# A change to a kernel

A Trainium2 kernel in raw Bass. Each change is traced through the code before it is run; then its result is given, and at the end why.

## The inputs

From the reference program:

~~~python
D_MODEL = 1024
BATCH = 1
SEQ = 512
DEPTH = 2
N_META = 16
HG_HEADS = 8
HG_KDIM = 128
HG_VDIM = 128
HG_WIDTH = HG_HEADS * HG_VDIM
HG_QK_WIDTH = HG_HEADS * HG_KDIM
CHUNK = 16
AT_HEADS = 8
AT_HEAD_DIM = 64
AT_WIDTH = AT_HEADS * 2 * AT_HEAD_DIM
MIX_WIDTH = HG_WIDTH + AT_WIDTH
Q_BLOCK = 128
ROPE_THETA = 10000.0
NORM_EPS = 1e-6
F_FLOOR = 1e-30
IN_COLS = (HG_QK_WIDTH, HG_QK_WIDTH, HG_QK_WIDTH, HG_WIDTH, HG_WIDTH,
           AT_WIDTH, AT_WIDTH, AT_WIDTH, AT_WIDTH)
IN_WIDTH = 9216
kernel_name = "hymba_hgrn2_diffattn_encoder"
_drawn_inputs = setup_inputs
def setup_inputs(seed: int = 0) -> dict:
    key = jax.random.key(seed)
    ks = jax.random.split(key, 10)
    f32 = jnp.float32
    return {
        "x": jax.random.normal(ks[0], (BATCH, SEQ, D_MODEL), f32),
        "meta_tokens": jax.random.normal(ks[1], (N_META, D_MODEL), f32),
        "norm_g": 1.0 + 0.02 * jax.random.normal(ks[2], (DEPTH, D_MODEL), f32),
        "w_in": jax.random.normal(ks[3], (DEPTH, D_MODEL, IN_WIDTH), f32) * D_MODEL ** -0.5,
        "hg_lb_logits": jax.random.normal(ks[4], (DEPTH, 2, HG_QK_WIDTH), f32),
        "hg_norm_g": 1.0 + 0.02 * jax.random.normal(ks[5], (DEPTH, HG_VDIM), f32),
        "diff_lambda": 0.1 * jax.random.normal(ks[6], (DEPTH, 4, AT_HEAD_DIM), f32),
        "diff_subln_g": 1.0 + 0.02 * jax.random.normal(ks[7], (DEPTH, 2 * AT_HEAD_DIM), f32),
        "w_out": jax.random.normal(ks[8], (DEPTH, MIX_WIDTH, D_MODEL), f32) * MIX_WIDTH ** -0.5,
        "final_norm_g": 1.0 + 0.02 * jax.random.normal(ks[9], (D_MODEL,), f32),
    }
def setup_inputs(seed=0):
    import zlib
    import numpy as np
    out = dict(_drawn_inputs(seed))
    spreads = {}
    factors = {'hg_norm_g': 4.737, 'diff_subln_g': 6.23, 'final_norm_g': 2.855}
    for name, (base, spread) in spreads.items():
        noise = np.random.default_rng([zlib.crc32(name.encode()), seed]).standard_normal(out[name].shape)
        drawn = base * np.exp(spread * noise) if base else spread * noise
        out[name] = jnp.asarray(drawn.astype(out[name].dtype))
    for name, factor in factors.items():
        out[name] = (out[name] * factor).astype(out[name].dtype)
    return out
~~~

## The kernel

This version passes the check below. Parts that the changes do not touch are left out, as marked.

~~~python
import math
from contextlib import ExitStack
import concourse.bass as bass
import numpy as np
from concourse import mybir
P = 128
DEPTH = 2
D_MODEL = 1024
N_META = 16
SEQ = 512
T = N_META + SEQ
HALF = T // 2
HG_HEADS = 8
AT_HEADS = 8
AT_HEAD_DIM = 64
HEADS = HG_HEADS + AT_HEADS
KT = D_MODEL // P
IN_TILES = 9216 // P
OUT_TILES = D_MODEL // P
NORM_EPS = 1e-6
F_FLOOR = 1e-30
ROPE_THETA = 10000.0
N_CHUNKS = SEQ // P
# ... lines 24 to 27 left out
LAST = DEPTH - 1
# ... lines 29 to 31 left out
TOTALS_AT = {}
# ... lines 33 to 36 left out
TOTALS = _at
# ... lines 38 to 49 left out
UNITS = layer_units()
LAYER_UNITS = len(UNITS)
# ... lines 52 to 54 left out
OUT_LATE = OUT_B + EARLY_TILES
OUT_C = OUT_LATE + 2
# ... lines 57 to 102 left out
    earlier, now = pieces_by(c, s - 2), pieces_by(c, s - 1)
# ... lines 104 to 115 left out
def gated_by(l, what, c):
    at = l * (3 * HG_HEADS + AT_HEADS)
# ... lines 118 to 132 left out
    for i, at in sorted(LANDED.items()):
        while at in taken:
# ... lines 135 to 156 left out
def encoder_trunk(nc, x_t, w_units, norm_g, lb_logits, hg_gain, lambdas, at_gain, final_g,
# ... lines 158 to 165 left out
    N_CUT = 3
    ctx = ExitStack()
    with ctx:
        def sb(name, shape, dt=f32):
            return ctx.enter_context(nc.sbuf_tensor(name, shape, dt))
        def sem(name):
            return ctx.enter_context(nc.semaphore(name))
# ... lines 173 to 175 left out
        mix_hi = sb("mix_hi", [P, 8, T], f32r)
        mix_lo = sb("mix_lo", [P, 8, T], f32r)
        w_raw = sb("w_raw", [P, N_RAW, KT, P])
        w_hi = sb("w_hi", [P, N_CUT, KT, P], f32r)
        w_lo = sb("w_lo", [P, N_CUT, KT, P], f32r)
        masks = sb("masks", [P, LEVELS - 1, P], i32)
        ident = sb("ident", [P, P])
        ones = sb("ones", [P, P])
        cos_sin = sb("cos_sin", [P, 2, T])
        g_in = sb("g_in", [P, DEPTH, KT])
        g_final = sb("g_final", [P, KT])
        g_hg = sb("g_hg", [P, DEPTH])
        g_at = sb("g_at", [P, DEPTH])
        lb = sb("lb", [P, DEPTH, 2 * HG_HEADS])
        one_minus_lb = sb("one_minus_lb", [P, DEPTH, 2 * HG_HEADS])
        lb_work = sb("lb_work", [P, 4, 2 * HG_HEADS])
        lam_sum = sb("lam_sum", [P, DEPTH, 2])
        lam = sb("lam", [P, DEPTH])
        stage = sb("stage", [P, 2, 2, T])
        gate_f = sb("gate_f", [P, 3, T])
        totals = sb("totals", [P, 2, TOTALS])
        decay = sb("decay", [P, 4, T])
        ops = sb("ops", [P, 2, 4, T])
# ... lines 199 to 208 left out
        v_main = sb("v_main", [P, N_CHUNKS, P])
        v_meta = sb("v_meta", [P, P])
        cols = sb("cols", [P, 2 * N_CHUNKS, P])
        state_f = sb("state_f", [P, N_CHUNKS, P])
        state_b = sb("state_b", [P, N_CHUNKS, P])
        lam_in = state_f[:, :, :].rearrange("p a (b d) -> p a b d", b=2)
        lam_prod = state_b[:, 0:DEPTH, :].rearrange("p a (b d) -> p (a b) d", b=2)
        score = sb("score", [P, N_CHUNKS, P])
        score_meta = sb("score_meta", [P, P])
# ... lines 218 to 223 stand in the diff
        rms_inv = sb("rms_inv", [P, T])
        eps_count = sb("eps_count", [P, 1])
        warm = sb("warm", [P, 1])
        neg_max = sb("neg_max", [P, 2, 2])
        row_sum = sb("row_sum", [P, 2, 2])
        row_inv = sb("row_inv", [P, 2, 2])
        proj = [ctx.enter_context(nc.psum_tensor(f"proj{i}", [P, 2, 512], f32)) for i in range(2)]
        pair = ctx.enter_context(nc.psum_tensor("pair", [P, 2, 512], f32))
        main = ctx.enter_context(nc.psum_tensor("main", [P, 512], f32))
        meta = ctx.enter_context(nc.psum_tensor("meta", [P, 512], f32))
# ... lines 234 to 239 left out
        out_stored = sem("out_stored")
        ones_set = sem("ones_set")
        pads_set = sem("pads_set")
        hi_cut = sem("hi_cut")
        lo_cut = sem("lo_cut")
        unit_done = sem("unit_done")
        evacuated = [sem(f"evacuated{i}") for i in range(2)]
        stage_read = sem("stage_read")
# ... lines 248 to 267 left out
        root_ready = sem("root_ready")
# ... lines 269 to 276 left out
        pt_ready = sem("pt_ready")
        pv_done = sem("pv_done")
        pv_read = sem("pv_read")
        h_sq = sem("h_sq")
        h_sq_added = sem("h_sq_added")
        h_sq_summed = sem("h_sq_summed")
        u_hi_ready = sem("u_hi_ready")
# ... lines 284 to 290 stand in the diff
        k_scaled = sem("k_scaled")
        stack_hi = sem("stack_hi")
        stack_lo = sem("stack_lo")
        stacked = sem("stacked")
        lb_exp = sem("lb_exp")
        lb_max = sem("lb_max")
        act_step = sem("act_step")
        dve_step = sem("dve_step")
        def tile_order(l):
            return TILE_ORDER if l > 0 else tuple(range(KT))
        def wait_tile(eng, n, k):
            tile = tile_order(n)[k]
            if n == 0:
                eng.wait_ge(x_in[tile], 16)
            elif tile < EARLY_TILES - 1:
                eng.wait_ge(last_added, (n - 1) * (EARLY_TILES - 1) + tile + 1)
            else:
                t = (n - 1) * LAYER_UNITS + (OUT_C if tile == EARLY_TILES - 1 else unit_of(tile))
                eng.wait_ge(evacuated[t % 2], evac_count(t))
        halves = (slice(0, HALF), slice(HALF, T))
        comps = (slice(0, AT_HEAD_DIM), slice(AT_HEAD_DIM, P))
        both = slice(0, HALF)
        def chunk(c):
            return slice(N_META + c * P, N_META + (c + 1) * P)
        def evac_count(t):
            return t // 2 + 1
        def last_out(l, j):
            return pair if j % 2 == 0 else proj[(l * LAYER_UNITS + OUT_C) % 2]
        def squares(j):
            return slice((j % N_CHUNKS) * P, (j % N_CHUNKS + 1) * P)
        def two(ap):
            return ap.rearrange("p (h n) -> p h n", h=2)
        def block_half(x, m, half):
            first = 0 if m < N_META else N_META
            return x[:, :, first:T].rearrange("p a (b h m) -> p a b h m", h=2, m=m)[:, :, :, half, :]
        def block_totals(a, m, half):
            n = (T if m <= N_META else SEQ) // m
# ... lines 328 to 330 left out
            return src.rearrange("p a (b h) -> p a b h", h=2)[:, :, :, half]
        def grown(l, what, bank):
            return bank[:, 0, 0:SEQ] if short(l, what) else bank[:, :, both]
        def rows_of(l, what, x):
            return x[:, N_META:T] if short(l, what) else two(x)
        def tokens(l, what):
            return slice(N_META if short(l, what) else 0, T)
        def normed(n):
            return slice(N_META if n == DEPTH else 0, T)
# ... lines 340 to 349 stand in the diff
                           ap=[[8 * T, P], [2 * m, n // (2 * m)], [T + m, 2], [1, m]])
        def moved_halves(c, first, m):
            at = 0 if m < N_META else N_META
            whole = halves_of(c, first, m, at, T - at)
            part, blocks, half, one = whole.ap
            return bass.AP(tensor=whole.tensor, offset=whole.offset, ap=[part, half, blocks, one])
        def facing_totals(m, first):
            at = gate_f[:, :, 0:T] if m == 1 else totals[:, :, TOTALS_AT[m]:TOTALS]
            skip = 1 if m == N_META else 0
            n_pairs = (T if m < N_META else SEQ) // (2 * m)
            across = at.ap[1][0]
            start, stride = (skip + 1, across - 1) if first == KF else (across + skip + 1, -across - 1)
            return bass.AP(tensor=at.tensor, offset=at.offset + start,
                           ap=[at.ap[0], [stride, 2], [2, n_pairs], [0, m]])
        block = ctx.enter_context(nc.Block())
        @block.sync
        def _(sp):
            def stack_other(a):
                sp.wait_ge(stack_lo, 4 * a + 2)
                for comp, rows in enumerate(comps):
                    sp.dma_start(q_stack[comps[1 - comp], comp, :].bitcast(f32), gate_f[rows, 2, :])\
                        .then_inc(stacked, 16)
                sp.wait_ge(stack_hi, 4 * (a + 1))
                for comp, rows in enumerate(comps):
                    sp.dma_start(k_stack[comps[1 - comp], comp, :].bitcast(f32),
                                 k_stack[rows, comp, :].bitcast(f32)).then_inc(stacked, 16)
            sp.dma_start(g_in[:, :, :], norm_g).then_inc(gain_in, 16)
            sp.dma_start(h[:, 0, :], x_t[:, 0, :]).then_inc(x_in[0], 16)
            for u in range(DEPTH * LAYER_UNITS):
                if u == 1:
                    for k in range(1, KT):
                        sp.dma_start(h[:, k, :], x_t[:, k, :]).then_inc(x_in[k], 16)
                if u == N_RAW:
                    for dst, src in ((ident[:, :], identity), (lb[:, :, :], lb_logits), (g_hg[:, :], hg_gain),
                                     (g_at[:, :], at_gain), (g_final[:, :], final_g),
                                     (lam_in[:, :, :, :], lambdas)):
                        sp.dma_start(dst, src).then_inc(consts_in, 16)
                if u == N_RAW + 1:
                    sp.dma_start(masks[:, :, :], level_masks).then_inc(masks_in, 16)
                    sp.dma_start(cos_sin[:, :, :], rope).then_inc(tables_in, 16)
                if u == LAYER_UNITS:
                    sp.wait_ge(stage_read, 3 * HEADS)
                    sp.dma_start(cos_sin[:, :, :], rope).then_inc(tables_in, 16)
                if u >= N_RAW:
                    sp.wait_ge(lo_cut, u - N_RAW + 1)
# ... lines 395 to 404 stand in the diff
            pool.memset(eps_count[:, :], D_MODEL * NORM_EPS).then_inc(ones_set, 1)
            pool.memset(o_sums[:, :], 0.0).then_inc(ones_set, 1)
            pool.memset(minus_half[:, :], -0.5).then_inc(ones_set, 1)
            pool.memset(v_meta[:, :], 0.0).then_inc(pads_set, 1)
            pool.memset(score_meta[:, :], 0.0).then_inc(pads_set, 1)
            pool.memset(cols[:, 7, :], 0.0).then_inc(pads_set, 1)
            pool.memset(o_rows[:, N_CHUNKS, :], 0.0).then_inc(pads_set, 1)
            pool.memset(k_low[:, :, :].bitcast(f32), 0.0).then_inc(pads_set, 1)
            def invert_rms(n):
# ... lines 414 to 416 left out
                pool.tensor_scalar(o_inv[:, :], o_sums[:, :], P * NORM_EPS, None, ALU.add)\
# ... lines 418 to 421 left out
            def cut_mixed(n):
                pool.wait_ge(mix_hi_ready, n + 1)
                ts = tokens(n // HEADS, "outA")
                pool.tensor_tensor(mix_lo[:, n % 8, ts], mixed_t[:, ts],
                                   mix_hi[:, n % 8, ts].bitcast(f32), ALU.subtract)\
                    .then_inc(mix_lo_ready, 1)
            for l in range(DEPTH):
# ... lines 429 to 435 left out
        def _(act):
# ... lines 437 to 442 left out
            def cut_high(u):
                act.wait_ge(raw_in[u % N_RAW], 16 * (u // N_RAW + 1))
                if u >= N_CUT:
                    act.wait_ge(unit_done, u - N_CUT + 1)
                act.activation(w_hi[:, u % N_CUT, :, :], w_raw[:, u % N_RAW, :, :], ACT.Copy)\
                    .then_inc(hi_cut, 1)
            def square_h(n, k):
                wait_tile(act, n, k)
                if k >= 4:
                    act.wait_ge(h_sq_added, n * (KT - 2) + max(k - 4, 1))
                act.activation(decay[:, k % 4, normed(n)], h[:, tile_order(n)[k], normed(n)], ACT.Square)\
                    .then_inc(h_sq, 1)
            def cut_u_high(l, k):
                tile = tile_order(l)[k]
                if k == 0 and l > 0:
                    act.wait_ge(unit_done, (l - 1) * LAYER_UNITS + OUT_B)
                if k == 0 and l == 0:
                    act.wait_ge(dve_step, 1)
                wait_tile(act, l, k)
                act.activation(u_hi[:, tile, :], h[:, tile, :], ACT.Copy, scale=g_in[:, l, tile:tile + 1])\
# ... lines 463 to 474 stand in the diff
                if t + N_CUT < DEPTH * LAYER_UNITS:
                    cut_high(t + N_CUT)
            def evacuate(l, i):
                what, c, j, _ = UNITS[i]
                t = l * LAYER_UNITS + i
                if what in ("aq", "ak"):
                    use = (l * HEADS + c) * 3 + STAGE_USE[what]
                    act.wait_ge(unit_done, t + 1)
                    if use >= 2:
                        act.wait_ge(stage_read, use - 1)
                    act.activation(rows_of(l, what, stage[:, use % 2, 0, :]), grown(l, what, proj[t % 2]), ACT.Copy,
                                   scale=AT_HEAD_DIM ** -0.5 if what == "aq" else 1.0)\
                        .then_inc(evacuated[t % 2], 1)
            def gate(l, i):
                what, c, _, _ = UNITS[i]
                t = l * LAYER_UNITS + i
                use = (l * HEADS + c) * 3 + STAGE_USE[what]
                a, b = (stage[:, use % 2, x, tokens(l, what)] for x in range(2))
                if what in ("zf", "zb"):
                    d = 0 if what == "zf" else 1
                    row = d * HG_HEADS + c
                    act.wait_ge(evacuated[t % 2], evac_count(t))
                    w = step(act.activation(b, a, ACT.Sigmoid, scale=-1.0))
# ... lines 498 to 501 left out
                    act.activation(ops[:, c % 2, (KF, KB)[d], :], b, ACT.Copy,
                                   scale=one_minus_lb[:, l, row:row + 1]).then_inc(k_scaled, 1)
                elif what in ("g", "ag"):
                    act.wait_ge(evacuated[t % 2], evac_count(t))
                    if what == "g":
                        act.activation(a, b, ACT.Sigmoid).then_inc(gated, 1)
                    else:
                        act.activation(a, b, ACT.Tanh, scale=0.5).then_inc(gated, 1)
            def copy_v(n):
                act.wait_ge(v_turned, n + 1)
                step(act.activation(v_main[:, :, :], main[:, :].rearrange("p (c n) -> p c n", c=4), ACT.Copy))
                act.activation(v_meta[0:N_META, :], meta[0:N_META, 0:P], ACT.Copy).then_inc(v_ready, 1)
            def scale_output(n):
                act.wait_ge(o_inv_ready, n + 1)
                chunks = query_chunks(n // HEADS)
                for j in range(chunks):
                    rows = P if j < N_CHUNKS else N_META
                    ins = act.activation(o_rows[0:rows, j, :], o_rows[0:rows, j, :], ACT.Copy,
                                         scale=o_inv[0:rows, j:j + 1])
# ... lines 521 to 524 left out
            def copy_diagonal(g):
                act.wait_ge(level_done, g * LEVELS + 1)
                act.activation(score[:, :, :], pair[:, 0, :].rearrange("p (c n) -> p c n", c=N_CHUNKS),
                               ACT.Copy).then_inc(level_read, 1)
            def copy_keys(g, c, lv):
# ... lines 530 to 538 left out
                act.activation(dst, halves_of(c, KF, m, first, T - first), ACT.Copy).then_inc(k_copied, 1)
            def copy_queries(g, c, lv):
# ... lines 541 to 546 left out
                act.activation(dst, halves_of(c, QB, m, first, T - first), ACT.Copy).then_inc(q_copied, 1)
            def hgrn(l, c, s):
# ... lines 549 to 559 left out
                if s == TURN_KEYS:
                    copy_v(n)
                    act.wait_ge(k_turned, 2 * g + 1)
                    act.activation(cols[:, 0:4, :], pair[:, 0, :].rearrange("p (c n) -> p c n", c=4),
                                   ACT.Copy).then_inc(k_ready, 1)
# ... lines 565 to 638 left out
            def stack_high(l, c, i):
                act.wait_ge(stage_read, 3 * (l * HEADS + c) + i + 1)
# ... lines 641 to 643 left out
            def round_mixed(l, c):
                n = l * HEADS + c
                if c >= HG_HEADS:
                    act.wait_ge(unit_done, l * LAYER_UNITS + OUT_A_END)
                act.wait_ge(mixed, n + 1)
                ts = tokens(l, "outA")
                act.activation(mix_hi[:, c % 8, ts], mixed_t[:, ts], ACT.Copy).then_inc(mix_hi_ready, 1)
# ... lines 651 to 653 left out
            for k in range(KT):
# ... lines 655 to 657 left out
                square_h(0, k)
            for u in range(1, N_CUT):
                cut_high(u)
            root(0)
            for l in range(DEPTH):
# ... lines 663 to 667 left out
                for i, what in enumerate(HG_TILES):
                    raise_next(l * LAYER_UNITS + i)
                    if what in ("zf", "zb", "g"):
                        gate(l, i)
                for c in range(HEADS):
                    for s in range(steps_of(c)):
# ... lines 674 to 683 left out
                        for i in units_raised(c, s):
                            raise_next(l * LAYER_UNITS + i)
                for i in units_raised(HEADS, 0):
                    raise_next(l * LAYER_UNITS + i)
                round_mixed(l, HEADS - 1)
                act.wait_ge(act_step, own[0])
                load_root_table()
                k = 0
                for i in range(OUT_LATE, LAYER_UNITS):
                    if i < OUT_C:
                        raise_next(l * LAYER_UNITS + i)
# ... lines 695 to 705 stand in the diff
            def step(ins):
                own[0] += 1
                ins.then_inc(dve_step, 1)
                return own[0]
            def after(w):
                dve.wait_ge(dve_step, w)
            made = {}
            def prepare_exponents():
# ... lines 714 to 719 left out
                w = step(dve.tensor_tensor(lam_prod[:, :, :], lam_in[:, :, 0, :], lam_in[:, :, 1, :],
                                           ALU.mult))
                after(w)
                dve.tensor_reduce(lam_sum[:, :, :].rearrange("p a b -> p (a b)"), lam_prod[:, :, :],
                                  axis=X, op=ALU.add).then_inc(lb_max, 1)
            def prepare_lower_bounds():
                dve.wait_ge(lb_exp, 1)
                w = step(dve.tensor_tensor(lb_work[:, 2, :], lb_work[:, 0, :], lb_work[:, 1, :], ALU.add))
                after(w)
                w = step(dve.reciprocal(lb_work[:, 3, :], lb_work[:, 2, :]))
                after(w)
                step(dve.tensor_tensor(lb_work[:, 0, :], lb_work[:, 0, :], lb_work[:, 3, :], ALU.mult))
                w = step(dve.tensor_tensor(lb_work[:, 1, :], lb_work[:, 1, :], lb_work[:, 3, :], ALU.mult))
                after(w)
                w = step(dve.tensor_tensor(lb_work[:, 2, :], lb_work[:, 0, :], lb_work[:, 1, :], ALU.add))
# ... lines 735 to 738 left out
                dve.tensor_scalar(one_minus_lb[:, :, :], lb[:, :, :], -1.0, 1.0, ALU.mult, ALU.add)\
# ... lines 740 to 753 left out
            def cut_low(u):
                dve.wait_ge(hi_cut, u + 1)
                dve.tensor_tensor(w_lo[:, u % N_CUT, :, :], w_raw[:, u % N_RAW, :, :],
                                  w_hi[:, u % N_CUT, :, :].bitcast(f32), ALU.subtract).then_inc(lo_cut, 1)
# ... lines 758 to 761 left out
            def add_squares(n, k):
                dve.wait_ge(h_sq, n * KT + k + 1)
                if k > 1:
                    dve.wait_ge(h_sq_added, n * (KT - 2) + k - 1)
                ts = normed(n)
                dve.tensor_tensor(sq[:, ts], decay[:, 0, ts] if k == 1 else sq[:, ts], decay[:, k % 4, ts],
                                  ALU.add).then_inc(h_sq_added, 1)
            def invert_roots(n):
                dve.wait_ge(root_ready, n + 1)
                after(step(dve.reciprocal(rms_inv[:, normed(n)], rms_inv[:, normed(n)])))
            def cut_u_low(l, k):
                tile = tile_order(l)[k]
                wait_tile(dve, l, k)
                dve.wait_ge(u_hi_ready, l * KT + k + 1)
                dve.scalar_tensor_tensor(u_lo[:, tile, :], h[:, tile, :], g_in[:, l, tile:tile + 1],
                                         u_hi[:, tile, :].bitcast(f32), ALU.mult, ALU.subtract)\
                    .then_inc(u_lo_ready, 1)
            def scale_tables(l):
                dve.wait_ge(tables_in, 16 * (l + 1))
                dve.tensor_tensor(cos_sin[:, :, :], cos_sin[:, :, :],
                                  rms_inv[:, :].unsqueeze(1).to_broadcast([P, 2, T]), ALU.mult)\
                    .then_inc(tables_scaled, 1)
                dve.wait_ge(tables_scaled, l + 1)
            def evacuate(l, i):
# ... lines 786 to 788 left out
                t = l * LAYER_UNITS + i
                g = l * HG_HEADS + c
                dve.wait_ge(unit_done, t + 1)
                use = (l * HEADS + c) * 3 + STAGE_USE.get(what, 0)
                if what in ("zf", "zb", "g", "ag") and use >= 2:
                    dve.wait_ge(stage_read, use - 1)
                if what in ("zf", "zb", "g"):
                    if 2 * g + (what == "g") > 0:
                        dve.wait_ge(k_scaled, 2 * g + (what == "g"))
                    dst = stage[:, use % 2, 1 if what == "g" else 0, :]
                elif what == "ag":
                    dst = stage[:, use % 2, 1, :]
                elif what == "q":
                    if g > 0:
                        dve.wait_ge(level_done, (g - 1) * LEVELS + 1)
                        dve.wait_ge(qk_ready, (g - 1) * READY + 2)
                    dst = q_raw
                else:
                    if l * HEADS + c > 0:
                        dve.wait_ge(v_turned, l * HEADS + c)
# ... lines 809 to 819 stand in the diff
                n = l * HEADS + c
                if what in ("outA", "outB"):
                    dve.wait_ge(unit_done, t + 1)
                    sums = rows_of(l, what, h[:, j, :])
                    dve.tensor_tensor(sums, sums, grown(l, what, proj[t % 2]), ALU.add)\
                        .then_inc(evacuated[t % 2], 1)
# ... lines 826 to 828 left out
                if what == "outC":
                    for tile in range(EARLY_TILES):
                        first = l * LAYER_UNITS + unit_of(tile)
                        dve.wait_ge(evacuated[first % 2], evac_count(first))
                        if tile < EARLY_TILES - 1:
                            dve.wait_ge(last_done, l * (EARLY_TILES - 1) + tile + 1)
                        else:
                            dve.wait_ge(unit_done, t + 1)
                        sums = rows_of(l, what, h[:, tile, :])
                        dve.tensor_tensor(sums, sums, grown(l, what, last_out(l, tile)), ALU.add)\
                            .then_inc(last_added if tile < EARLY_TILES - 1 else evacuated[t % 2], 1)
                        add_squares(l + 1, TILE_ORDER.index(tile) - 1)
                    return
                use = n * 3 + STAGE_USE[what]
                if what in ("aq", "ak"):
                    dve.wait_ge(evacuated[t % 2], evac_count(t))
                else:
                    dve.wait_ge(gated, gated_by(l, what, c))
                if use:
                    dve.wait_ge(stage_read, use)
                ts = tokens(l, what)
                a, b = stage[:, use % 2, 0, ts], stage[:, use % 2, 1, ts]
                if what in ("zf", "zb"):
# ... lines 852 to 854 left out
                    w = step(dve.tensor_scalar(a, a, oml, lb[:, l, row:row + 1], ALU.mult, ALU.add))
                    after(w)
                    dve.tensor_scalar(gate_f[:, d, :], a, F_FLOOR, None, ALU.max)\
                        .then_inc(stage_read, 1)
                elif what == "g":
                    dve.tensor_tensor(gates[:, c % 2, ts], a, b, ALU.mult).then_inc(stage_read, 1)
                elif what == "ag":
                    dve.scalar_tensor_tensor(gates[:, c % 2, ts], a, 1.0, b, ALU.add, ALU.mult)\
                        .then_inc(stage_read, 1)
# ... lines 864 to 869 left out
            def finish_turn(l, i):
# ... lines 871 to 879 left out
                dve.tensor_tensor(gate_f[:, 0 if what == "aq" else 1, ts], a, b, ALU.add).then_inc(stage_read, 1)
# ... lines 881 to 916 left out
            def start_operands(l, c):
# ... lines 918 to 922 left out
                dve.wait_ge(evacuated[t % 2], evac_count(t))
                dve.wait_ge(stage_read, 3 * (l * HEADS + c) + 2)
# ... lines 925 to 927 left out
            def widen_keys(g, c, lv):
# ... lines 929 to 936 left out
                dve.tensor_tensor(keys, keys, facing_totals(m, KF), ALU.mult).then_inc(k_widened, 1)
            def widen_queries(g, c, lv):
# ... lines 939 to 942 left out
                dve.tensor_tensor(queries, queries, facing_totals(m, QB), ALU.mult).then_inc(qk_ready, 1)
            def chain_back(g):
# ... lines 945 to 948 left out
                at = TOTALS_AT[P]
# ... lines 950 to 954 left out
            def chain_forward(g):
                dve.wait_ge(kv_done, 2 * g + 2)
                w = step(dve.tensor_copy(state_f[:, 0, :], pair[:, 1, 0:P]))
                at = TOTALS_AT[P]
# ... lines 959 to 977 left out
            def gate_main(l, c):
# ... lines 979 to 981 left out
                dve.wait_ge(stage_read, 3 * n + 3)
# ... lines 983 to 990 left out
            def gate_meta(l, c):
# ... lines 992 to 995 left out
                dve.scalar_tensor_tensor(mixed_t[:, 0:N_META], meta[:, 0:N_META], gain,
                                         gates[:, c % 2, 0:N_META], ALU.mult, ALU.mult).then_inc(mixed, 1)
# ... lines 998 to 1032 left out
            def attend(l, c, s):
# ... lines 1034 to 1043 left out
                if comp == 0 and 1 <= i < 1 + chunks:
# ... lines 1045 to 1056 left out
                    dve.scalar_tensor_tensor(qk_dec[r, j % 2, 0, :], e1, row_inv[r, j % 2, 1:2], e0,
                                             ALU.mult, ALU.add).then_inc(p_ready, 1)
# ... lines 1059 to 1069 left out
            for l in range(DEPTH):
# ... lines 1071 to 1104 left out
                    follow(l, i)
                cut_after(l, units_cut(HEADS, 0))
                cut_after(l, units_cut(HEADS, 1))
                gate_main(l, HEADS - 1)
                gate_meta(l, HEADS - 1)
                for i in range(OUT_LATE, OUT_C):
# ... lines 1111 to 1117 stand in the diff
                    if l < LAST:
# ... lines 1119 to 1125 stand in the diff
                what, c, j, _ = UNITS[i]
                t = l * LAYER_UNITS + i
                if k == 0:
                    pe.wait_ge(lo_cut, t + 1)
                    if t >= 2:
                        pe.wait_ge(evacuated[t % 2], evac_count(t - 2))
# ... lines 1132 to 1137 left out
                if i == 0:
                    tile = tile_order(l)[k]
                    pe.wait_ge(u_lo_ready, l * KT + k + 1)
                hi, lo = (mix_hi, mix_lo) if what in ("outA", "outB") else (u_hi, u_lo)
                wh, wl = w_hi[:, t % N_CUT, tile, :], w_lo[:, t % N_CUT, tile, :]
                for w, x, p in ((wh, hi, 0), (wh, lo, 1), (wl, hi, 2)):
                    for n, cols_n in enumerate((slice(N_META, T),) if short(l, what) else halves):
                        out = proj[t % 2][:, n, 0:SEQ if short(l, what) else HALF]
                        ins = pe.matmul(out, w, x[:, tile, cols_n],
                                        start=(k == 0 and p == 0), stop=(k == last_k and p == 2))
                if k == last_k:
                    ins.then_inc(unit_done, 1)
            def last_piece(l, tile):
                t = l * LAYER_UNITS + OUT_C
                if tile == 0:
                    pe.wait_ge(lo_cut, t + 1)
                elif tile == 1:
                    pe.wait_ge(evacuated[t % 2], evac_count(t - 2))
                else:
                    pe.wait_ge(last_added, l * (EARLY_TILES - 1) + tile - 1)
                wh, wl = w_hi[:, t % N_CUT, tile, :], w_lo[:, t % N_CUT, tile, :]
                for w, x, p in ((wh, mix_hi, 0), (wh, mix_lo, 1), (wl, mix_hi, 2)):
                    for n, cols_n in enumerate((slice(N_META, T),) if l == LAST else halves):
                        out = last_out(l, tile)[:, n, 0:SEQ if l == LAST else HALF]
                        ins = pe.matmul(out, w, x[:, EARLY_K, cols_n],
                                        start=(p == 0), stop=(p == 2))
                ins.then_inc(last_done if tile < EARLY_TILES - 1 else unit_done, 1)
# ... lines 1165 to 1167 left out
            def sum_squares(n):
                if n == 0:
                    pe.wait_ge(ones_set, 4)
                pe.wait_ge(h_sq_added, (n + 1) * (KT - 2))
                for b, cols_out, cols_n in normed_halves(n):
                    pe.matmul(pair[:, b, cols_out], ones[:, :], sq[:, cols_n], start=True, stop=False)
                pe.wait_ge(h_sq, (n + 1) * KT)
                for b, cols_out, cols_n in normed_halves(n):
# ... lines 1176 to 1181 stand in the diff
                t = l * LAYER_UNITS + FIRST_UNIT[c] + (3 if c < HG_HEADS else 2)
                pe.wait_ge(evacuated[t % 2], evac_count(t))
                if l * HEADS + c > 0:
                    pe.wait_ge(o_taken, l * HEADS + c)
                for j in range(N_CHUNKS):
                    pe.transpose(main[:, j * P:(j + 1) * P], v_t[:, chunk(j)], ident[:, :])
                pe.transpose(meta[0:N_META, 0:P], v_t[:, 0:N_META], ident[:, :]).then_inc(v_turned, 1)
            def level(l, g, c, lv):
# ... lines 1190 to 1196 left out
                def operands(at, n):
                    if lv == 0:
                        return k_sum[:, at:at + n], q_raw[:, at:at + n]
                    return k_level[:, lv % 2, at:at + n], q_level[:, lv % 2, at:at + n]
                if lv < META_LEVELS and l < LAST:
                    k, q = operands(0, N_META)
                    pe.matmul(meta[0:N_META, lv * N_META:(lv + 1) * N_META], k, q, start=True, stop=True)
                for j in range(N_CHUNKS):
                    k, q = operands(N_META + j * P, P)
                    ins = pe.matmul(pair[:, lv % 2, j * P:(j + 1) * P], k, q, start=True, stop=True)
                ins.then_inc(level_done, 1)
            def turn_main(n):
                pe.wait_ge(o_scaled, n + 1)
                for j in range(N_CHUNKS):
                    ins = pe.transpose(main[:, j * P:(j + 1) * P], o_rows[:, j, :], ident[:, :])
                ins.then_inc(o_turned, 1)
            def turn_meta(n):
                if n // HEADS == LAST:
                    return
                pe.transpose(meta[:, 0:P], o_rows[:, N_CHUNKS, :], ident[:, :])\
# ... lines 1217 to 1278 left out
            def attend(l, c, s):
# ... lines 1280 to 1312 left out
                if comp == 1 and 1 <= i < 1 + chunks:
# ... lines 1314 to 1321 left out
                    for kk in range(4):
                        pe.transpose(main[:, kk * P:kk * P + rows], p[:, chunk(kk)], ident[0:rows, 0:rows])
                    pe.transpose(meta[0:N_META, 0:rows], p[:, 0:N_META], ident[0:rows, 0:rows])\
                        .then_inc(p_turned, 1)
            for l in range(DEPTH):
                for k in range(KT):
                    piece(l, 0, k)
                    if k == (KT - 1 if l == 0 else KT // 2):
                        sum_squares(l)
# ... lines 1331 to 1341 left out
                turn_meta(l * HEADS + HEADS - 1)
                for k in range(EARLY_K - 2, EARLY_K):
                    piece(l, OUT_LATE, k)
                for k in range(EARLY_K):
                    piece(l, OUT_LATE + 1, k)
                piece(l, OUT_LATE, EARLY_K)
# ... lines 1348 to 1361 stand in the diff
    group = {"q": 0, "zf": 1, "zb": 2, "v": 3, "g": 4, "aq": 5, "ak": 6, "av": 7, "ag": 8}
    for l in range(DEPTH):
        for i, (what, c, j, _) in enumerate(UNITS):
            if what == "outC":
                tile = w_out[l][-P:].reshape(P, KT, P).transpose(1, 0, 2).reshape(D_MODEL, P)
            elif what in ("outA", "outB"):
                rows = slice(0, D_MODEL) if what == "outA" else slice(D_MODEL, 2 * D_MODEL)
                tile = w_out[l][rows, j * P:(j + 1) * P]
            else:
                at = group[what] * D_MODEL + (c % HG_HEADS) * P
                tile = w_in[l][:, at:at + P]
                if what in ("aq", "ak"):
                    tile = tile[:, turn]
            units[l * LAYER_UNITS + i] = tile.reshape(KT, P, P).transpose(1, 0, 2)
    return units
def constants():
# ... lines 1378 to 1382 left out
    inv = np.float32(ROPE_THETA) ** (-np.arange(0, AT_HEAD_DIM, 2, dtype=np.float32) / np.float32(AT_HEAD_DIM))
    ang = np.arange(T, dtype=np.float32)[None, :] * inv.astype(np.float32)[:, None]
    rope = np.empty((P, 2, T), np.float32)
    row = np.arange(P)
    pair = (row % AT_HEAD_DIM) // 2
    rope[:, 0] = np.cos(ang)[pair]
    rope[:, 1] = np.sin(ang)[pair] * np.where(row % 2 == 0, -1.0, 1.0)[:, None]
    return masks, np.eye(P, dtype=np.float32), rope
def kernel(x, meta_tokens, norm_g, w_in, hg_lb_logits, hg_norm_g, diff_lambda, diff_subln_g,
# ... lines 1392 to 1399 left out
    arrays = {
        "x_t": tokens.T.reshape(KT, P, T).transpose(1, 0, 2),
        "w_units": packed_weights(w_in, w_out),
        "norm_g": norm_g.reshape(DEPTH, KT, P).transpose(2, 0, 1),
        "lb_logits": hg_lb_logits.reshape(DEPTH, 2 * HG_HEADS, P).transpose(2, 0, 1),
        "hg_gain": hg_norm_g.T,
        "lambdas": np.broadcast_to(diff_lambda.reshape(1, DEPTH * 2, 2, AT_HEAD_DIM),
                                   (P, DEPTH * 2, 2, AT_HEAD_DIM)),
        "at_gain": diff_subln_g.T,
        "final_g": final_norm_g.reshape(KT, P).T,
        "level_masks": masks,
        "identity": identity,
        "rope": rope,
    }
    arrays = {k: np.ascontiguousarray(v) for k, v in arrays.items()}
# ... lines 1415 to 1421 stand in the diff
~~~

## The check

Each version is built for the chip and then run in the instruction-level simulator with its race detector on. The run must end, and the outputs must be finite and agree with the reference within bounds. A version can fail by a data race, a semaphore race, a deadlock, NaN or inf, wrong values, a read of memory that it has not written, or a refusal by the build. The simulator fills memory that was never written with NaN and refuses most reads of bytes that still belong to an earlier tile.

## Change 1, to the kernel above

~~~diff
--- before.py
+++ after.py
@@ -218,6 +218,8 @@
         o_rows = sb("o_rows", [P, N_CHUNKS + 1, P])
         o_sums = sb("o_sums", [P, N_CHUNKS + 1])
         o_inv = sb("o_inv", [P, N_CHUNKS + 1])
+        rows_base = sb("rows_base", [P, N_CHUNKS])
+        rows_rms = sb("rows_rms", [P, N_CHUNKS])
         minus_half = sb("minus_half", [P, N_CHUNKS + 1])
         mixed_t = sb("mixed_t", [P, T])
         sq = mixed_t
@@ -284,7 +286,18 @@
         gated = sem("gated")
         tables_scaled = sem("tables_scaled")
         u_lo_ready = sem("u_lo_ready")
-        out_ready = sem("out_ready")
+        gained = sem("gained")
+        half_done = sem("half_done")
+        half_added = sem("half_added")
+        half_squared = sem("half_squared")
+        tile_gained = sem("tile_gained")
+        out_turned = sem("out_turned")
+        squares_summed = sem("squares_summed")
+        base_ready = sem("base_ready")
+        last_summed = sem("last_summed")
+        rows_inv = sem("rows_inv")
+        out_by_act = sem("out_by_act")
+        out_by_dve = sem("out_by_dve")
         bounds_ready = sem("bounds_ready")
         last_done = sem("last_done")
         last_added = sem("last_added")
@@ -340,10 +353,21 @@
         def normed_halves(n):
             return ((0, slice(0, SEQ), normed(n)),) if n == DEPTH else \
                 tuple((b, both, keys) for b, keys in enumerate(halves))
-        def u_out(k):
-            if k < 4:
-                return decay[:, k, N_META:T]
-            return ops[:, 0, k - 4, N_META:T]
+        def rows_out(j):
+            return (ops[:, 0, :, :] if j < 2 else decay)[:, 2 * (j % 2):2 * (j % 2) + 2, N_META:T]
+        def gained_out(tile):
+            if tile < 4:
+                return ops[:, 1, tile, N_META:T]
+            return stage[:, tile // 2 % 2, tile % 2, N_META:T]
+        last_unit = DEPTH * LAYER_UNITS - 1
+        def turned_out(j, half):
+            other = 1 - last_unit % 2
+            return ((pair[:, 0, :], pair[:, 1, :]), (main[:, :], proj[other][:, 1, :]),
+                    (proj[other][:, 0, :], proj[1 - other][:, 0, :]), (pair[:, 0, :], pair[:, 1, :]))[j][half]
+        def token_half(b):
+            return slice(b * SEQ // 2, (b + 1) * SEQ // 2)
+        def h_half(b):
+            return slice(N_META + b * SEQ // 2, N_META + (b + 1) * SEQ // 2)
         def halves_of(c, first, m, cols_at, n):
             at = ops[:, c % 2, first, cols_at:cols_at + n]
             return bass.AP(tensor=at.tensor, offset=at.offset,
@@ -395,10 +419,11 @@
                 sp.dma_start(w_raw[:, u % N_RAW, :, :], w_units[u]).then_inc(raw_in[u % N_RAW], 16)
                 if u % LAYER_UNITS in STACK_AFTER:
                     stack_other(u // LAYER_UNITS * AT_HEADS + STACK_AFTER[u % LAYER_UNITS])
-            for k in range(KT):
-                sp.wait_ge(out_ready, k + 1)
-                sp.dma_start(out_t[k], u_out(k)).then_inc(out_stored, 16)
-            sp.wait_ge(out_stored, 16 * KT)
+            for j in range(N_CHUNKS):
+                sp.wait_ge(out_by_act, j + 1)
+                sp.wait_ge(out_by_dve, j + 1)
+                sp.dma_start(out_t[j], rows_out(j)).then_inc(out_stored, 16)
+            sp.wait_ge(out_stored, 16 * N_CHUNKS)
         @block.gpsimd
         def _(pool):
             pool.memset(ones[:, :], 1.0).then_inc(ones_set, 1)
@@ -463,12 +488,33 @@
                     .then_inc(u_hi_ready, 1)
             def root(n):
                 act.wait_ge(h_sq_summed, n + 1)
-                if n == DEPTH:
-                    act.activation(rms_inv[:, normed(n)], pair[:, 0, 0:SEQ], ACT.Sqrt, bias=eps_count[:, :])\
-                        .then_inc(root_ready, 1)
-                else:
-                    act.activation(two(rms_inv[:, :]), pair[:, :, both], ACT.Sqrt, bias=eps_count[:, :])\
-                        .then_inc(root_ready, 1)
+                act.activation(two(rms_inv[:, :]), pair[:, :, both], ACT.Sqrt, bias=eps_count[:, :])\
+                    .then_inc(root_ready, 1)
+            def gain_out(k):
+                tile = tile_order(DEPTH)[k]
+                if k == 0:
+                    act.wait_ge(stage_read, 3 * HEADS * DEPTH)
+                wait_tile(act, DEPTH, k)
+                act.activation(gained_out(tile), h[:, tile, N_META:T], ACT.Copy, scale=g_final[:, tile:tile + 1])\
+                    .then_inc(gained, 1)
+            def square_half(b):
+                act.wait_ge(half_added, b + 1)
+                if b == 0:
+                    act.wait_ge(h_sq_added, DEPTH * (KT - 2) + KT - 4)
+                tile = tile_order(DEPTH)[KT - 1]
+                act.activation(decay[:, (KT - 1) % 4, h_half(b)], h[:, tile, h_half(b)], ACT.Square)\
+                    .then_inc(half_squared, 1)
+            def root_rows(j):
+                if j == 0:
+                    act.wait_ge(base_ready, 1)
+                act.wait_ge(last_summed, j // 2 + 1)
+                act.activation(rows_rms[:, j:j + 1], meta[:, N_CHUNKS + j:N_CHUNKS + j + 1], ACT.Sqrt,
+                               bias=rows_base[:, j:j + 1]).then_inc(root_ready, 1)
+            def scale_rows(j):
+                act.wait_ge(rows_inv, j // 2 + 1)
+                act.wait_ge(out_turned, 2 * j + 1)
+                act.activation(rows_out(j)[:, 0, :], turned_out(j, 0), ACT.Copy, scale=rows_rms[:, j:j + 1])\
+                    .then_inc(out_by_act, 1)
             def load_root_table():
                 step(act.activation(warm[:, :], eps_count[:, :], ACT.Sqrt))
             def raise_next(t):
@@ -695,11 +741,25 @@
                     for _ in range(EARLY_TILES if i == OUT_C else 1):
                         if l < LAST:
                             cut_u_high(l + 1, k)
-                        square_h(l + 1, k)
+                            square_h(l + 1, k)
+                        elif k < KT - 1:
+                            square_h(l + 1, k)
+                            gain_out(k)
                         k += 1
                     if i >= OUT_C:
                         raise_next(l * LAYER_UNITS + i)
-                root(l + 1)
+                if l < LAST:
+                    root(l + 1)
+            square_half(0)
+            root_rows(0)
+            root_rows(1)
+            square_half(1)
+            for j in range(2):
+                scale_rows(j)
+            root_rows(2)
+            root_rows(3)
+            for j in range(2, N_CHUNKS):
+                scale_rows(j)
         @block.vector
         def _(dve):
             own = [0]
@@ -809,11 +869,31 @@
                     dst = v_t[:, :]
                 dve.tensor_tensor(rows_of(l, what, dst), grown(l, what, proj[t % 2]), rows_of(l, what, rms_inv),
                                   ALU.mult).then_inc(evacuated[t % 2], 1)
-            def norm_out():
-                invert_roots(DEPTH)
-                for k in range(KT):
-                    dve.scalar_tensor_tensor(u_out(k), h[:, k, N_META:T], g_final[:, k:k + 1],
-                                             rms_inv[:, N_META:T], ALU.mult, ALU.mult).then_inc(out_ready, 1)
+            def add_half(b):
+                if b == 0:
+                    dve.wait_ge(half_done, 1)
+                else:
+                    dve.wait_ge(unit_done, last_unit + 1)
+                tile = tile_order(DEPTH)[KT - 1]
+                dve.tensor_tensor(h[:, tile, h_half(b)], h[:, tile, h_half(b)],
+                                  proj[last_unit % 2][:, b, 0:SEQ // 2], ALU.add).then_inc(half_added, 1)
+            def gain_half(b):
+                tile = tile_order(DEPTH)[KT - 1]
+                dve.wait_ge(half_added, b + 1)
+                dve.tensor_scalar(gained_out(tile)[:, token_half(b)], h[:, tile, h_half(b)],
+                                  g_final[:, tile:tile + 1], None, ALU.mult).then_inc(tile_gained, 1)
+            def base_rows():
+                dve.wait_ge(squares_summed, 1)
+                dve.tensor_scalar(rows_base[:, :], meta[:, 0:N_CHUNKS], D_MODEL * NORM_EPS, None, ALU.add)\
+                    .then_inc(base_ready, 1)
+            def invert_rows(b):
+                dve.wait_ge(root_ready, DEPTH + 2 * (b + 1))
+                dve.reciprocal(rows_rms[:, 2 * b:2 * b + 2], rows_rms[:, 2 * b:2 * b + 2]).then_inc(rows_inv, 1)
+                dve.wait_ge(rows_inv, b + 1)
+            def scale_rows(j):
+                dve.wait_ge(out_turned, 2 * (j + 1))
+                dve.tensor_scalar(rows_out(j)[:, 1, :], turned_out(j, 1), rows_rms[:, j:j + 1], None, ALU.mult)\
+                    .then_inc(out_by_dve, 1)
             def follow(l, i):
                 what, c, j, _ = UNITS[i]
                 t = l * LAYER_UNITS + i
@@ -1111,7 +1191,7 @@
                     follow(l, i)
                 for i in range(OUT_LATE, OUT_C):
                     cut_after(l, [i])
-                for i in range(OUT_C, LAYER_UNITS):
+                for i in range(OUT_C, LAYER_UNITS - (l == LAST)):
                     follow(l, i)
                     if i > OUT_C:
                         add_squares(l + 1, TILE_ORDER.index(UNITS[i][2]) - 1)
@@ -1119,7 +1199,18 @@
                         for k in CUT_AFTER.get(i, ()):
                             cut_u_low(l + 1, k)
                     cut_after(l, [i])
-            norm_out()
+            add_squares(DEPTH, KT - 2)
+            add_half(0)
+            gain_half(0)
+            base_rows()
+            invert_rows(0)
+            add_half(1)
+            gain_half(1)
+            for j in range(2):
+                scale_rows(j)
+            invert_rows(1)
+            for j in range(2, N_CHUNKS):
+                scale_rows(j)
         @block.tensor
         def _(pe):
             def piece(l, i, k):
@@ -1176,6 +1267,44 @@
                     ins = pe.matmul(pair[:, b, cols_out], ones[:, :], decay[:, (KT - 1) % 4, cols_n],
                                     start=False, stop=True)
                 ins.then_inc(h_sq_summed, 1)
+            def half_piece(b, k):
+                t = last_unit
+                if b == k == 0:
+                    pe.wait_ge(lo_cut, t + 1)
+                    pe.wait_ge(evacuated[t % 2], evac_count(t - 2))
+                wh, wl = w_hi[:, t % N_CUT, k, :], w_lo[:, t % N_CUT, k, :]
+                for w, x, p in ((wh, mix_hi, 0), (wh, mix_lo, 1), (wl, mix_hi, 2)):
+                    ins = pe.matmul(proj[t % 2][:, b, 0:SEQ // 2], w, x[:, k, h_half(b)],
+                                    start=(k == 0 and p == 0), stop=(k == KT - 1 and p == 2))
+                if k == KT - 1:
+                    ins.then_inc(half_done if b == 0 else unit_done, 1)
+            def sum_squared():
+                pe.wait_ge(h_sq_added, (DEPTH + 1) * (KT - 2))
+                for j in range(N_CHUNKS):
+                    ins = pe.matmul(meta[:, j:j + 1], sq[:, chunk(j)], ones[:, 0:1], start=True, stop=True)
+                ins.then_inc(squares_summed, 1)
+            def sum_last(b):
+                pe.wait_ge(half_squared, b + 1)
+                for j in range(2 * b, 2 * b + 2):
+                    at = N_CHUNKS + j
+                    ins = pe.matmul(meta[:, at:at + 1], decay[:, (KT - 1) % 4, chunk(j)], ones[:, 0:1],
+                                    start=True, stop=True)
+                ins.then_inc(last_summed, 1)
+            def turn_rows(j, halves_now=(0, 1)):
+                for half in halves_now:
+                    if half == 0 and j == 0:
+                        pe.wait_ge(gained, KT - 1)
+                    if half == 1 and j % 2 == 0:
+                        pe.wait_ge(tile_gained, j // 2 + 1)
+                    if j == 2 and half == 0:
+                        pe.wait_ge(evacuated[(last_unit - 1) % 2], evac_count(last_unit - 1))
+                    if j == 3:
+                        pe.wait_ge(out_by_dve if half else out_by_act, 1)
+                    for tile in range(4 * half, 4 * half + 4):
+                        at = (tile - 4 * half) * P
+                        ins = pe.transpose(turned_out(j, half)[:, at:at + P],
+                                           gained_out(tile)[:, j * P:(j + 1) * P], ident[:, :])
+                    ins.then_inc(out_turned, 1)
             def turn_v(l, c):
                 if l == 0 and c == 0:
                     pe.wait_ge(consts_in, 16 * 6)
@@ -1348,14 +1477,26 @@
                 piece(l, OUT_LATE + 1, EARLY_K)
                 last_piece(l, 0)
                 last_piece(l, 1)
-                for i in range(OUT_C + 1, LAYER_UNITS):
+                for i in range(OUT_C + 1, LAYER_UNITS - (l == LAST)):
                     for k in range(KT):
                         if i == OUT_C + 1 and k == KT // 2 - 1:
                             last_piece(l, 2)
                         if i == OUT_C + 1 and k == EARLY_K - 1:
                             last_piece(l, 3)
                         piece(l, i, k)
-            sum_squares(DEPTH)
+            for k in range(KT):
+                half_piece(0, k)
+            for k in range(KT - 3):
+                half_piece(1, k)
+            sum_squared()
+            sum_last(0)
+            for k in range(KT - 3, KT):
+                half_piece(1, k)
+            for j in range(2):
+                turn_rows(j)
+            sum_last(1)
+            for j in range(2, N_CHUNKS):
+                turn_rows(j)
 def packed_weights(w_in, w_out):
     units = np.empty((DEPTH * LAYER_UNITS, P, KT, P), w_in.dtype)
     turn = np.arange(P).reshape(2, 2, 32).transpose(0, 2, 1).reshape(P)
@@ -1415,7 +1556,7 @@
     nc = bacc.Bacc("TRN2", target_bir_lowering=False, num_devices=1, dynamic_dma_scratch_size=1024)
     args = [nc.dram_tensor(k, v.shape, mybir.dt.from_np(v.dtype), kind="ExternalInput").ap()
             for k, v in arrays.items()]
-    out = nc.dram_tensor("out_t", (KT, P, SEQ), mybir.dt.float32, kind="ExternalOutput").ap()
+    out = nc.dram_tensor("out_t", (N_CHUNKS, P, 2, SEQ), mybir.dt.float32, kind="ExternalOutput").ap()
     encoder_trunk(nc, *args, out)
     r = run_bass_kernel_spmd(nc, [arrays], core_ids=[0])
-    return r.results[0]["out_t"].reshape(D_MODEL, SEQ).T.reshape(1, SEQ, D_MODEL)
+    return r.results[0]["out_t"].reshape(1, SEQ, D_MODEL)
~~~

### Trace

1. Hunks in order.
- New SBUF `rows_base` and `rows_rms`, [P, 4] each (16 B per partition each).
- `out_ready` goes. Twelve semaphores come, from `gained` to `out_by_dve`.
- `u_out` goes. `rows_out` (ops[:,0], decay), `gained_out` (ops[:,1], stage), `turned_out` (pair, main, proj banks), `token_half` and `h_half` come.
- SP stores four token chunks instead of eight tiles.
- ACT: `root` loses its DEPTH arm; `gain_out`, `square_half`, `root_rows`, `scale_rows` come. Its last-layer loop stops at k=6, then a tail.
- DVE: `norm_out` goes; `add_half`, `gain_half`, `base_rows`, `invert_rows`, `scale_rows` come. The loop ends one unit early.
- PE: `half_piece`, `sum_squared`, `sum_last`, `turn_rows` replace the last unit and `sum_squares(DEPTH)`.
- `out_t` becomes (4, P, 2, SEQ), and the return drops its transpose.

2. Unit numbering. `last_unit = DEPTH * LAYER_UNITS - 1` is odd, so the last unit owns proj[1] and `other` = 0. ACT's k runs over two late units, EARLY_TILES at OUT_C, then the rest. The special `last_piece` calls are 0 to 3, so EARLY_TILES = 4 and 2+4+2 = 8 tiles: OUT_C, OUT_C+1 and OUT_C+2 = last. Then t-2 is OUT_C, and `evacuated[t % 2] >= evac_count(t - 2)` comes from its fourth tile. That frees proj[1] before `half_piece(0,0)`.

3. Is a square lost? outC adds k=1..4, `follow(OUT_C+1)` is followed by k=5, and the new call does `add_squares(DEPTH, KT - 2)`, k=6. h_sq_added reaches 12+6 = 18, which is `(DEPTH + 1) * (KT - 2)`. The k=6 add needs h_sq >= 23, supplied by ACT's seventh `square_h(2, k)`. This mapping takes TILE_ORDER from its use, as its line is left out.

4. Decay slot 3. It held k=3's square, consumed at h_sq_added 15. `square_half(0)` waits 12+4 = 16, so the slot is free. It writes columns 16..271, and `sum_last(0)` reads chunks 0 and 1, the same columns. Half 1 covers 272..527 and chunks 2, 3.

5. Last unit. Half 0 goes to proj[1] bank 0, half 1 to bank 1, each with its own start and stop. `add_half(0)` reads bank 0 after half_done while PE writes bank 1, a different bank. half_done reaches 1 and unit_done reaches last_unit+1. The operand waits within `piece` are left out, but OUT_C+1 has already used every mix tile on PE.

6. Nothing left waits for the last unit's `evacuated`: ACT calls `wait_tile` only for k<7, and PE asks for `last_unit - 1`. root_ready has 2 from the two surviving roots, then 3..6; `invert_rows` waits 4 and 6.

7. Output staging. `gained_out` gives ops[:,1,0..3] and stage (0,0),(0,1),(1,0),(1,1) for tiles 4..7, all distinct. Stage is released by `stage_read >= 3 * HEADS * DEPTH` = 96. The aliases near ops are left out; the final mixed chain precedes these late tiles. The turns read tile 7's first half after tile_gained 1 and its second after 2, matching j=0,1 and j=2,3.

8. PSUM for the turns. Chunk 0 uses pair 0 and 1: `gained >= 7` comes after ACT waited last_added for tiles 0..2, so pair's last sums were read. Chunk 1 uses main and proj[0] bank 1; a short unit writes only bank 0. Chunk 2 uses proj[0] bank 0, guarded by `evacuated`, and proj[1] bank 0, guarded by tile_gained 2, which follows the add of half 0. Chunk 3 reuses pair only after out_by_act 1 and out_by_dve 1.

9. A cycle? PE reaches `sum_last(0)` without needing the new DVE rows. ACT roots 0 and 1 need last_summed 1 and base_ready 1, then DVE inverts and adds half 1. That releases `square_half(1)`, then `sum_last(1)`. Turns 0 and 1 need tile_gained 1 only. Both `scale_rows(0)` calls precede the second roots, so chunk 3 gets its releases. No cycle closes.

10. Meta bank, first trip. PE runs `sum_squared`: four N=1 matmuls to meta[:,0:4], then squares_summed=1. Next on PE is `sum_last(0)`, guarded only by `pe.wait_ge(half_squared, b + 1)`, writing meta[:,4:6]. DVE's `base_rows` waits `squares_summed` and reads `meta[:, 0:N_CHUNKS]`. Does anything put that read before PE's write to the same bank?
half_squared 1 comes from ACT after half_added 1, which DVE raises in `add_half(0)`, earlier than `base_rows` in DVE's stream. base_ready goes to ACT's `root_rows(0)`, which comes after `square_half(0)`; PE does not wait on it. So read and write are unordered.

11. Can they meet in time? half_done is raised before five k-steps of half 1, fifteen 256-column matmuls, over 1.5 µs. The half add and the square cost roughly 0.4 µs each, so half_squared is likely set when `sum_squared` ends. PE then goes directly into `sum_last(0)` while squares_summed releases DVE. The Trainium skill's PSUM page says that a TensorE write and a VectorE read of one bank and quadrant collide even at disjoint columns, and asks for semaphores per bank. Bytes 0..15 against 16..23 of one 2 KiB bank are that case, on all four quadrants.

12. Other meta accesses. ACT reads columns 4 and 5 in roots 0 and 1 before it issues `square_half(1)`, whose increment gates `sum_last(1)`. ACT's roots follow base_ready, hence DVE's read. Only the pair of step 10 is open. Clearing written-bits leaves data in columns 0..3, so values would stand in a byte-wise view.

13. Values and stores. The root is sqrt(last + (sum + D_MODEL*NORM_EPS)), the former sum. Transposes put tokens on partitions, halves of 512 features join, and (4,128,2,512) reshapes to 512 by 1024. Each store waits both engines' counts j+1. `rows_out(3)` covers decay 2 and 3 only after `sum_last(1)` has been read, since out_turned 7 and 8 follow it on PE. Operands are legal: fp32 [P,1] scalars, fp32 PSUM reads. The growth of 32 B cannot be totalled, as buffers are left out.

14. Weighing: deadlock, counts, values and the remaining banks close. The one open place is `base_rows` reading meta while `sum_last(0)` writes it, with no semaphore between them. The forecast is a PSUM bank conflict at meta. The doubt is whether the detector judges by bank or by bytes; by bytes, the version would pass.

Verdict before the run: it fails with a data race (chance of passing: 42 in 100).

### Result

The version failed with a data race.

~~~text
PsumBankConflict: PSUM bank conflict (core 0): DVE READ(meta) and the earlier PE WRITE(meta) both use PSUM bank 7, partitions 0-31, and nothing orders them: the earlier instruction is PE instruction #9925 and engine DVE is only synchronized with PE instructions through #9923.
Prior Instruction I-19630 :  PE Matmult out=[dt.float32@meta_set+5:[[512, 128], [1, 1]]] in=[dt.float32@ones_set:[[128, 128], [1, 1]], dt.float32@decay_set+1728:[[2112, 128], [1, 128]]] start_tensor_calc=True stop_tensor_calc=True tile_size=(128, 128) tile_position=(0, 0)  update:S[last_summed]++1
Current Instruction I-8281 : DVE TensorScalarPtr wait:S[squares_summed]>=1 out=[dt.float32@rows_base_set:[[4, 128], [1, 4]]] in=[dt.float32@meta_set:[[512, 128], [1, 4]], 0.001024] op0=AluOpType.add reverse0=False op1=AluOpType.bypass reverse1=False apply_transpose=False is_tensor_scalar_addr=False is_scalar_tensor_tensor=False is_tensor_tensor_scan=False negate_second_output=False  update:S[base_ready]++1
~~~

## Trying a fix

Step 10 found this: PE #9925 is a `sum_last(0)` matmul into `meta` (column 5), I-8281 is `base_rows`, and DVE's PE knowledge ends at #9923. A repair can order that read before `sum_last(0)`; `base_ready`, already raised by the read, can do so on PE.

~~~diff
--- before.py
+++ after.py
@@ -1285,4 +1285,6 @@
                 ins.then_inc(squares_summed, 1)
             def sum_last(b):
+                if b == 0:
+                    pe.wait_ge(base_ready, 1)
                 pe.wait_ge(half_squared, b + 1)
                 for j in range(2 * b, 2 * b + 2):
~~~

`base_ready` comes when `base_rows` completes, so its read precedes both `sum_last` calls. Before it DVE needs only `half_done`, `half_added` and `squares_summed`, all supplied before PE's new wait, so no cycle forms. The sole increment keeps ACT's wait sound, and no space is added. ACT's reads of columns 4 and 5 still precede half 1's sums. The remaining risk is a later fault in the turns or stores, hidden by this stop. Chance of passing: 88 in 100.

The patched version passed the check.

The run confirms the cure: the patched version passed, though it was not run on a chip. PE's wait for `base_ready` adds only the missing order and gives up the overlap of `base_rows` with `sum_last(0)`. "DVE needs only `half_done`, `half_added` and `squares_summed`" is false: `add_squares(DEPTH, KT - 2)` also waits on `h_sq` and `h_sq_added`. PE's own wait in `sum_squared` covers that add, so no cycle follows.

## Why change 1 failed

The deciding rule is on the Trainium skill's PSUM page: accesses of two engines to one bank and quadrant must be ordered even where the columns are disjoint. Before the change `sum_squares` filled `pair`, and ACT alone read it, after `h_sq_summed`.

On a chip. By the same page, accesses that overlap in time raise `PSUM_COLLISION`, and the read mostly returns wrong data. Whether they overlap on a given run is not run.

The trace in hindsight. The forecast was right, and step 10 decided it by naming the exact pair. The recounts hold: 18 for `h_sq_added`, 23 for `h_sq`, 96 for `stage_read`, waits of 4 and 6 on `root_ready`. Step 12's statement that only that pair was open fits the pass of the patched version. Step 14's doubt, bank or bytes, is settled: the check judges by bank and partitions. Steps 3 and 7 rested on the left-out `TILE_ORDER`, step 7 also on left-out aliases near `ops`, and step 2 inferred `EARLY_TILES` from its uses. Step 11's overlap in time is an estimate, not run. Step 9's "Turns 0 and 1 need tile_gained 1 only" is false as written: `turn_rows(0)` also waits for `gained` at `KT - 1`, as step 8 uses. ACT raises that count before `square_half(0)`, so the finding that no cycle closes stands.

To carry over. When a change puts several small matmul results in one PSUM bank, check that any two accesses to that bank by different engines are ordered where they share a quadrant, by a wait or by a chain of waits, however disjoint the columns. Follow the producer's next instruction after its increment, since the reader's wait does not hold the producer back.
